# A change to a kernel

A Trainium2 kernel in raw Bass for eight cores. Each change is traced through the code before it is run; then its result is given, and at the end why.

## The inputs

From the reference program:

~~~python
D_MODEL = 1024
BATCH = 1
SEQ = 2048
DEPTH = 1
D_MIX = D_MODEL
D_CONV = D_MIX // 2
CONV_KERNEL = 31
D_GLA_V = D_MIX - D_CONV
D_GLA_K = D_GLA_V // 2
GLA_HEADS = 4
HEAD_K = D_GLA_K // GLA_HEADS
HEAD_V = D_GLA_V // GLA_HEADS
GATE_RANK = 16
GATE_TAU = 16.0
CHUNK = 64
D_FF = ((8 * D_MODEL + 3 * 256 - 1) // (3 * 256)) * 256
D_IN = 2 * D_CONV + 2 * D_GLA_K + 2 * D_GLA_V + GATE_RANK
EPS = 1e-6
kernel_name = "hybrid_conv_gla_adaln_block"
_drawn_inputs = setup_inputs
def setup_inputs(seed: int = 0) -> dict:
    key = jax.random.key(seed)
    ks = jax.random.split(key, 20)
    f32 = jnp.float32
    def nrm(k, shape, scale):
        return jax.random.normal(k, shape, f32) * scale
    return {
        "x": nrm(ks[0], (BATCH, SEQ, D_MODEL), 1.0),
        "c": nrm(ks[1], (BATCH, D_MODEL), 1.0),
        "w_ada": nrm(ks[2], (DEPTH, D_MODEL, 6 * D_MODEL), D_MODEL ** -0.5),
        "b_ada": nrm(ks[3], (DEPTH, 6 * D_MODEL), 0.02),
        "g_mix": 1.0 + nrm(ks[4], (DEPTH, D_MODEL), 0.02),
        "w_in": nrm(ks[5], (DEPTH, D_MODEL, D_IN), D_MODEL ** -0.5),
        "conv_w": nrm(ks[6], (DEPTH, CONV_KERNEL, D_CONV), CONV_KERNEL ** -0.5),
        "conv_b": nrm(ks[7], (DEPTH, D_CONV), 0.02),
        "ln_g": 1.0 + nrm(ks[8], (DEPTH, D_CONV), 0.02),
        "ln_b": nrm(ks[9], (DEPTH, D_CONV), 0.02),
        "w_a2": nrm(ks[10], (DEPTH, GATE_RANK, D_GLA_K), GATE_RANK ** -0.5),
        "b_a2": nrm(ks[11], (DEPTH, D_GLA_K), 0.02),
        "gla_norm_g": 1.0 + nrm(ks[12], (DEPTH, HEAD_V), 0.02),
        "w_out": nrm(ks[13], (DEPTH, D_MIX, D_MODEL), D_MIX ** -0.5),
        "g_ffn": 1.0 + nrm(ks[14], (DEPTH, D_MODEL), 0.02),
        "w_ffn_in": nrm(ks[15], (DEPTH, D_MODEL, 2 * D_FF), D_MODEL ** -0.5),
        "w_ffn_out": nrm(ks[16], (DEPTH, D_FF, D_MODEL), D_FF ** -0.5),
        "w_ada_final": nrm(ks[17], (D_MODEL, 2 * D_MODEL), D_MODEL ** -0.5),
        "b_ada_final": nrm(ks[18], (2 * D_MODEL,), 0.02),
        "g_final": 1.0 + nrm(ks[19], (D_MODEL,), 0.02),
    }
def setup_inputs(seed=0):
    import zlib
    import numpy as np
    out = dict(_drawn_inputs(seed))
    spreads = {}
    factors = {'g_mix': 4.868,
     'conv_b': 48.919,
     'ln_g': 64.0,
     'ln_b': 64.0,
     'b_a2': 8.0,
     'gla_norm_g': 8.0,
     'g_ffn': 15.584,
     'g_final': 9.499,
     'b_ada_final': 3.147}
    for name, (base, spread) in spreads.items():
        noise = np.random.default_rng([zlib.crc32(name.encode()), seed]).standard_normal(out[name].shape)
        drawn = base * np.exp(spread * noise) if base else spread * noise
        out[name] = __import__('jax').numpy.asarray(drawn.astype(out[name].dtype))
    for name, factor in factors.items():
        out[name] = (out[name] * factor).astype(out[name].dtype)
    return out
~~~

## The kernel

This version passes the check below. Parts that the changes do not touch are left out, as marked.

~~~python
from contextlib import ExitStack
import numpy as np
import concourse.bass as bass
from concourse import mybir
ALU = mybir.AluOpType
ACT = mybir.ActivationFunctionType
F32 = mybir.dt.float32
F32R = mybir.dt.float32r
U8 = mybir.dt.uint8
CORES = 8
P = 128
EPS = 1e-6
GATE_TAU = 16.0
C = 128
LEVELS = [64, 32, 16, 8, 4, 2, 1]
T, D = 2048, 1024
OWN = T // CORES
NCH = OWN // C
TAPS, DC = 31, 512
HALO = TAPS - 1
TH = HALO + OWN
KD = D // P
CT = DC // P
RANK, DK = 16, 256
KT = DK // P
HV, DV = 512, 128
HEADS = HV // DV
HEAD_K = DK // HEADS
DF = 2816
FT = DF // P
PT = (T - OWN) // P
KA = RANK + DK
A = KT * NCH
W = 1024
RAW = 5
SPLIT = 6
AHEAD = 3
NM = 512
SLOTS0 = 5
L = range(len(LEVELS))
CV, CG, Q = 0, DC, 2 * DC
K, V = Q + DK, Q + 2 * DK
OG = V + HV
AL = OG + HV
FIRST = (["a", "k0", "k1", "q0", "q1"] + [f"{s}{j}" for j in range(CT) for s in ("cg", "cv")]
         + [f"v{i}" for i in range(4)])
EARLIER = [n for i in range(PT + 1) for n in [f"xt{i}"] * (i < PT) + [f"xn{i - 1}"] * (i > 0)]
GATES = [f"og{j}" for j in range(CT)]
WOUT = [f"wo{k}" for k in range(KD)]
FFN = [f"{s}{f}" for f in range(FT) for s in ("ga", "up", "dn")]
STREAM = FIRST + EARLIER + GATES + WOUT + FFN
LAG = 2
USED = list(FIRST)
for _i in range(PT + LAG):
    USED += [f"xt{_i}" if _i < PT else f"og{_i - PT}"] + [f"xn{_i - LAG}"] * (_i >= LAG)
USED += GATES[LAG:] + WOUT
for _f in range(FT + 1):
# ... lines 58 to 64 stand in the diff
GT1_LATE = 1
BESIDE_TILE = {2: [("sc2", 6)], 3: [("sc2", 7)]} | {i: [("gt1", i - 4)] for i in range(4, 4 + KD - GT1_LATE)}
BESIDE_OUT = [("gt1", k) for k in range(KD - GT1_LATE, KD)]
BESIDE_FFN = {m * 6 + j: [(LATE[3 + m], 2 * j), (LATE[3 + m], 2 * j + 1)] for m in range(3) for j in range(KD // 2)}
FREED = ([(n + AHEAD + RAW, s) for n in sorted(BESIDE_OWN) for s in BESIDE_OWN[n]]
         + [(PLACE[f"xn{i}"] + RAW, s) for i in sorted(BESIDE_TILE) for s in BESIDE_TILE[i]]
         + [(PLACE["ga0"], s) for s in BESIDE_OUT]
         + [(PLACE[f"dn{f}"] + 3 + RAW, s) for f in sorted(BESIDE_FFN) for s in BESIDE_FFN[f]])
SUMS = [s for _, s in FREED]
WV_AFTER = ["xn3", "xn5", "xn7", "xn9"]
WV_PART = KD // len(WV_AFTER)
VECS = [("c", KD), ("sh1", KD), ("sc1", KD), ("sh2", KD), ("sc2", KD), ("g_mix", KD), ("g_ffn", KD), ("conv_b", CT),
        ("ln_g", CT), ("ln_b", CT), ("gla_g", 1), ("taps", TAPS * CT)]
COL, NCOL = {}, 0
for _name, _n in VECS:
    COL[_name] = NCOL
    NCOL += _n
class Line:
    def __init__(self, sem, names):
        self.sem, self.names, self.next = sem, list(names), 0
        self.at = {n: i + 1 for i, n in enumerate(self.names)}
    def done(self, instruction, name):
        assert self.names[self.next] == name, (self.names[self.next], name)
        self.next = (self.next + 1) % len(self.names)
        instruction.then_inc(self.sem, 1)
    def wait(self, engine, name, unit=0):
        value = unit * len(self.names) + self.at[name]
        if value > 0:
            engine.wait_ge(self.sem, value)
def build_program():
    nc = bass.Bass("TRN2", target_bir_lowering=False)
    def dram(name, shape, dtype=F32, kind="ExternalInput"):
        return nc.dram_tensor(name, shape, dtype, kind=kind).ap()
    d_vecs = dram("vecs", [P, NCOL])
    d_eye = dram("eye", [P, P])
    d_later = dram("later", [2, P, P])
    d_valid = dram("valid", [P, PT])
    d_a2 = dram("a2", [RANK + 1, DK])
    d_masks = dram("masks", [P, len(LEVELS) * (C // 2)])
    d_xo = dram("xo", [P, KD, TH])
    d_xown = dram("xown", [NCH, P, D])
    d_wka = dram("wka", [P, KD, KA])
    d_wv = dram("wv", [P, KD, HV])
    d_ada = dram("ada", [8, KD, P, D])
    d_rows = dram("rows", [5, P, D])
    d_win = dram("win", [len(FIRST) + len(GATES), P, W])
    d_xt = dram("xt", [PT, P, W])
    d_xn = dram("xn", [PT, P, W])
    d_wout = dram("wout", [KD, P, W])
    d_wfi = dram("wfi", [2 * FT, P, W])
    d_wfo = dram("wfo", [FT, P, W])
    d_out = dram("y", [OWN, D], kind="ExternalOutput")
    def source(name):
        s, i = name.rstrip("0123456789"), int(name.lstrip("abcdefghijklmnopqrstuvwxyz") or 0)
        if name in FIRST:
            return d_win[FIRST.index(name)]
        return {"og": lambda: d_win[len(FIRST) + i], "xt": lambda: d_xt[i], "xn": lambda: d_xn[i],
                "wo": lambda: d_wout[i], "ga": lambda: d_wfi[i], "up": lambda: d_wfi[FT + i],
                "dn": lambda: d_wfo[i]}[s]()
    with ExitStack() as ctx:
        def sem(name):
            return ctx.enter_context(nc.semaphore(name))
        base = (nc.sbuf_base + 63) // 64 * 64
        room = (nc.sbuf_usable_end - base - 64) // 4 * 4
        ctx.enter_context(nc.sbuf_tensor("arena", [P, room // 4], F32))
        class Region:
            end = 0
            def __init__(self, size):
                self.base = self.next = Region.end
                Region.end += (size + 63) // 64 * 64
                self.limit = Region.end
            def restart(self, at=0):
                self.next = self.base + at
                return self
            def put(self, name, shape, dtype=F32):
                size = int(np.prod(shape)) * (1 if dtype == U8 else 4)
                t = nc.alloc_sbuf_tensor_at(name, [P, *shape], dtype, offset=base + self.next)
                self.next += (size + 31) // 32 * 32
                assert self.next <= self.limit, (name, self.next, self.limit)
                return t
# ... lines 145 to 276 left out
        split_hi, split_lo_v, split_lo_p, used = (sem(n) for n in ("split_hi", "split_lo_v", "split_lo_p", "used"))
# ... lines 278 to 292 left out
        PROJ = [n for n in FIRST if n[0] != "v"] + [f"vn{n}" for n in range(NCH)]
# ... lines 294 to 296 left out
        og_a = Line(sem("og_a"), GATES)
# ... lines 298 to 352 left out
        def split(engine, name):
            if name in BY_POOL:
                engine.wait_ge(split_lo_p, [n for n in STREAM if n in BY_POOL].index(name) + 1)
            else:
                engine.wait_ge(split_lo_v, [n for n in STREAM if n not in BY_POOL].index(name) + 1)
        def through(engine, name):
            engine.wait_ge(used, RELEASED[name])
        def accumulated(engine, line, quarter, last):
            if quarter == QUARTERS[-1]:
                through(engine, last)
            else:
                line.wait(engine, quarter)
        def products(engine, name):
            through(engine, "v3" if name[:2] == "vn" else name)
        block = ctx.enter_context(nc.Block())
        @block.sync
        def _(sp):
            def stream(name):
                n = PLACE[name]
                if n >= RAW:
                    split(sp, STREAM[n - RAW])
                sp.dma_start(raw[:, n % RAW], source(name)).then_inc(loaded[n % RAW], 16)
            def matrices(s):
                m, k = SUMS[s]
                if s >= 2:
                    before = SUMS[s - 2]
                    ada_v.wait(sp, f"{before[0]}{before[1]}")
                sp.dma_start(ada[:, s % 2], d_ada[2 + LATE.index(m), k]).then_inc(ada_in[s % 2], 16)
            sp.dma_start(vecs[:], d_vecs).then_inc(vecs_in, 16)
            sp.dma_start(xo[:], d_xo).then_inc(xo_in, 16)
            for m, name in enumerate(M01):
                for k in range(KD):
                    n = m * KD + k
                    if n >= SLOTS0:
                        before = f"{M01[(n - SLOTS0) // KD]}{(n - SLOTS0) % KD}"
                        m0_v.wait(sp, before)
                    sp.dma_start(ada0[:, n % SLOTS0], d_ada[m, k]).then_inc(ada0_in[n % SLOTS0], 16)
            for n in range(2):
                stream(STREAM[n])
            for to, of in ((eye[:], d_eye), (later[:], d_later[0]), (upto[:], d_later[1]), (valid[:], d_valid),
                           (a2[0:RANK + 1, :], d_a2)):
                sp.dma_start(to, of).then_inc(const_in, 16)
            stream(STREAM[2])
            xn_p.wait(sp, "ss3")
            sp.dma_start(mask_in[:], d_masks).then_inc(masks_in, 16)
            for n in range(3, RAW):
                stream(STREAM[n])
            sp.dma_start(wka[:], d_wka).then_inc(wka_in, 16)
            for s in range(2):
                matrices(s)
            following = 2
            for n in range(RAW, len(STREAM)):
                stream(STREAM[n])
                if STREAM[n] in WV_AFTER:
                    gl_p.wait(sp, f"lev{L[-1]}")
                    part = WV_AFTER.index(STREAM[n])
                    k = slice(part * WV_PART, (part + 1) * WV_PART)
                    sp.dma_start(wv[:, k], d_wv[:, k]).then_inc(wv_in, 16)
                while following < len(SUMS) and FREED[following - 2][0] <= n:
                    matrices(following)
                    following += 1
            assert following == len(SUMS)
            for name, n, columns in (("0", 0, slice(0, D)), ("10", 1, half(0)), ("11", 1, half(1))):
                out_v.wait(sp, name)
                sp.dma_start(d_out[chunk(n), columns], e_out[:, n, columns]).then_inc(out_done, 16)
            sp.wait_ge(out_done, 16 * 3)
        @block.gpsimd
        def _(pool):
            def second_part(name):
                if name not in BY_POOL:
                    return
                n = PLACE[name]
                pool.wait_ge(split_hi, n + 1)
                pool.tensor_tensor(lo[:, n % SPLIT], raw[:, n % RAW], hi[:, n % SPLIT].bitcast(F32),
                                   ALU.subtract).then_inc(split_lo_p, 1)
            zero_p.done(pool.memset(qd[:], 0.0), "qd")
            xn_a.wait(pool, "rstd")
            for k in range(KD):
                xr_p.done(pool.tensor_tensor(xo[:, k], xo[:, k], xrs[:], ALU.mult), f"xr{k}")
            xn_p.wait(pool, "ss3")
            zero_p.done(pool.memset(st[:], 0.0), "st")
# ... lines 434 to 440 stand in the diff
                    zero_p.done(pool.memset(ql[:], 0.0), "ql")
            set_v.wait(pool, "ksum")
            for i in range(PT + LAG):
                if 1 <= i <= PT:
                    j = i - 1
                    pool.wait_ge(e_gh, i)
                    if j == 0:
                        gl_v.wait(pool, f"pick{L[-1]}")
# ... lines 449 to 456 stand in the diff
                    qd_p.done(pool.tensor_tensor(qd[:], qd[:], g_ecum[:].rearrange("p (a o t) -> p a o t", a=A, o=1)
                                                 .to_broadcast([P, A, 2, C]), ALU.mult), "qd")
                if 2 <= i:
                    j = i - 2
                    pool.wait_ge(ev_k, j + 1)
# ... lines 462 to 469 stand in the diff
                second_part(name)
# ... lines 471 to 478 stand in the diff
                x2_p.done(pool.tensor_tensor(e_out[:, n, half(h)], x1[:, n, half(h)], rows[:, 1, half(h)], ALU.mult), f"g{n}{h}")
        @block.scalar
        def _(act):
            def first_part(name):
                n = PLACE[name]
                act.wait_ge(loaded[n % RAW], 16 * (n // RAW + 1))
                if n >= SPLIT:
                    through(act, STREAM[n - SPLIT])
                act.activation(hi[:, n % SPLIT], raw[:, n % RAW], ACT.Copy).then_inc(split_hi, 1)
            def earlier_rstd(i, part):
                n = PLACE[f"xn{i}"]
                if part == 0:
                    act.wait_ge(loaded[n % RAW], 16 * (n // RAW + 1))
                    if i < 2:
                        through(act, STREAM[n - 1 - SPLIT])
                    elif i == 2:
                        gl_p.wait(act, f"lev{L[-1]}")
                    squares = hi[:, (n - 1) % SPLIT] if i < 2 else e_sqo[:]
                    e_sq.done(act.activation(squares, raw[:, n % RAW], ACT.Square, accum_out=e_ssq[:, i:i + 1]), "sq")
                else:
                    e_sq.wait(act, "sq", i)
                    e_sq.done(act.activation(e_rstd[:, i:i + 1], e_ssq[:, i:i + 1], ACT.Ln, scale=1.0 / D, bias=eps[:]), "ln")
                    e_sq.wait(act, "ln", i)
                    e_sq.done(act.activation(e_rstd[:, i:i + 1], e_rstd[:, i:i + 1], ACT.Exp, scale=-0.5), "rstd")
            def own_first_part(k):
                gain_v.wait(act, f"sh1-{k // 2}")
                h_a.wait(act, f"gain{k}")
                h_a.done(act.activation(h_hi[:, k], xo[:, k], ACT.Identity, bias=mods["m_sh1"][:, k:k + 1]), f"hi{k}")
            act.wait_ge(vecs_in, 16)
            set_a.done(act.activation(cact[:], vecs[:, COL["c"]:COL["c"] + KD], ACT.Silu), "cact")
            set_v.wait(act, "eps")
            act.wait_ge(xo_in, 16)
            for q in range(4):
                if q:
                    xn_p.wait(act, f"ss{q - 1}")
                xn_a.done(act.activation(xsq[:], xo[:, 2 * q:2 * q + 2], ACT.Square), f"sq{q}")
            xn_p.wait(act, "ss3")
            xn_a.done(act.activation(xrs[:], bank[7][:, 0:TH], ACT.Ln, scale=1.0 / D, bias=eps[:]), "ln")
            xn_a.wait(act, "ln")
            xn_a.done(act.activation(xrs[:], xrs[:], ACT.Exp, scale=-0.5), "rstd")
            gain_v.wait(act, "gain1")
            for k in range(KD):
                xr_p.wait(act, f"xr{k}")
                h_a.done(act.activation(xo[:, k], xo[:, k], ACT.Copy, scale=mods["gain1"][:, k:k + 1]), f"gain{k}")
            first_part(STREAM[0])
            for k in range(2):
                own_first_part(k)
            first_part(STREAM[1])
            act.wait_ge(const_in, 16 * CONSTS)
            set_v.wait(act, "ones")
            for name, to, of in (("later", later_r, later), ("upto", upto_r, upto)):
                set_a.done(act.activation(to[:], of[:], ACT.Copy), name)
            for k in range(2, KD):
                own_first_part(k)
                if k == 5:
                    first_part(STREAM[2])
            def fold(k0, k1):
                for k in range(k0, k1):
                    gain_v.wait(act, "gain1")
                    act.wait_ge(wka_in, 16)
                    wk_a.done(act.activation(wk_hi[:, k], wka[:, k], ACT.Copy, scale=mods["gain1"][:, k:k + 1]), f"hi{k}")
            def own_gate():
                gl_p.wait(act, "z")
                gl_a.done(act.activation(g_tmp[:], bank[4][:], ACT.Abs), "abs")
                gl_a.wait(act, "abs")
                gl_a.done(act.activation(g_tmp[:], g_tmp[:], ACT.Exp, scale=-1.0), "exp")
                gl_a.wait(act, "exp")
                gl_a.done(act.activation(g_tmp[:], g_tmp[:], ACT.Ln, bias=ones[:, 0:1]), "ln")
            def own_queries():
                proj_a.wait(act, "q1")
                zero_p.wait(act, "qd")
                for e in range(2):
                    r = slice(e * HEAD_K, (e + 1) * HEAD_K)
                    gl_a.done(act.activation(qd[r, :, e], g_q[r, :].rearrange("p (a t) -> p a t", t=C), ACT.Copy), f"qb{e}")
            def own_decays():
                gl_v.wait(act, f"cum{A - 1}")
                gl_v.wait(act, "la")
                gl_a.done(act.activation(g_ecum[:], g_cum[:], ACT.Exp), "ecum")
                for a in range(A):
                    c = slice(a * C, (a + 1) * C)
# ... lines 559 to 593 left out
            for n, name in enumerate(FIRST):
                if STREAM[n + AHEAD] in FIRST + ["xt0"]:
                    first_part(STREAM[n + AHEAD])
# ... lines 597 to 631 left out
            for i in range(PT + LAG):
# ... lines 633 to 638 left out
                for name in {PT - 1: [f"xn{i}"], PT: [], PT + 1: ["og3"]}.get(i, [f"xt{i + 1}"]):
# ... lines 640 to 662 left out
                if i < PT - 1:
                    first_part(f"xn{i}")
                if 1 <= i <= PT:
                    act.wait_ge(ev_k, j + 1)
                    if j >= 2:
                        through(act, f"xn{j - 2}")
# ... lines 669 to 690 left out
            through(act, f"xt{PT - 1}")
# ... lines 692 to 721 left out
            first_part("ga0")
            first_part("up0")
# ... lines 724 to 727 left out
            first_part("dn0")
# ... lines 729 to 731 left out
            for f in range(FT):
                for s in ("ga", "up"):
                    if f + 1 < FT:
# ... lines 735 to 739 left out
                if f + 1 < FT:
                    first_part(f"dn{f + 1}")
# ... lines 742 to 752 left out
                if f >= 2:
                    through(act, f"dn{f - 2}")
# ... lines 755 to 758 left out
        def _(dve):
            def second_part(name):
                if name in BY_POOL:
                    return
                n = PLACE[name]
                dve.wait_ge(split_hi, n + 1)
                dve.tensor_tensor(lo[:, n % SPLIT], raw[:, n % RAW], hi[:, n % SPLIT].bitcast(F32),
                                  ALU.subtract).then_inc(split_lo_v, 1)
# ... lines 767 to 799 left out
            second_part(STREAM[0])
# ... lines 801 to 914 left out
            for n, name in enumerate(FIRST):
                if STREAM[n + AHEAD] in FIRST + ["xt0"]:
                    second_part(STREAM[n + AHEAD])
                if name in BY_V:
                    conv_input(name)
                for m, k in BESIDE_OWN.get(n, []):
                    vector_step(m, k)
                if n in beside:
                    beside[n]()
                if 5 <= n < 5 + len(LEVELS) + 1:
                    mask(n - 5)
            set_v.done(dve.memset(e_at[0:RANK + 1, :], 1.0), "eaT")
            set_v.done(dve.memset(e_ksum[:], 0.0), "ksum")
            def conv_norm(step):
                if step == -1:
                    dve.wait_ge(ep_r, PT)
                    for j in range(CT):
                        conv_v.wait(dve, f"{j}t{TAPS - 1}")
                    for to, of, name in ((csq[0], (conv[:, 0], conv[:, 1]), "c01"), (csq[1], (conv[:, 2], conv[:, 3]), "c23"),
                                         (crs[:], (csq[0], csq[1]), "sum")):
                        if name == "sum":
                            ln_v.wait(dve, "c23")
                        ln_v.done(dve.tensor_tensor(to, *of, ALU.add), name)
                elif step == 0:
                    ln_p.wait(dve, "mean")
                    for j in range(CT):
                        ln_v.done(dve.scalar_tensor_tensor(conv[:, j], bank[3][:, 0:OWN], -1.0 / DC, conv[:, j],
                                                           ALU.mult, ALU.add), f"d{j}")
                    for to, of, name in ((csq[0], csq[1], "q01"), (csq[2], csq[3], "q23"), (csq[0], csq[2], "squares")):
                        ln_a.wait(dve, f"q{CT - 1}")
                        if name == "squares":
                            ln_v.wait(dve, "q23")
                        ln_v.done(dve.tensor_tensor(to, to, of, ALU.add), name)
                elif step == 1:
                    ln_a.wait(dve, "rstd")
                    for j in range(CT):
                        ln_v.wait(dve, f"d{j}")
                        ln_v.done(dve.tensor_tensor(conv[:, j], conv[:, j], crs[:], ALU.mult), f"n{j}")
                else:
                    for j in range(CT):
                        ln_a.wait(dve, f"hi{j}")
                        ln_v.done(dve.tensor_tensor(yc_lo[:, j], conv[:, j], yc_hi[:, j].bitcast(F32), ALU.subtract), f"lo{j}")
            def row_sum(to, name, h, b):
                dve.wait_ge(row_in[{"gt1": 0, "gt2": 1, "scf": 2, "shf": 3}[name]], 16)
                sum_p.wait(dve, f"{name}-{h}")
                row_v.done(dve.tensor_tensor(to[:, half(h)], b[:], to[:, half(h)], ALU.add), f"{name}-{h}")
            def convolve(first, count):
                for n in range(first, min(first + count, TAPS * CT)):
                    k, j = divmod(n, CT)
                    tap = vec("taps", k * CT + j)
                    if k == 0:
                        proj_v.wait(dve, f"cv{j}")
                        ins = dve.tensor_scalar(conv[:, j], u[:, j, 0:OWN], tap, vec("conv_b", j), ALU.mult, ALU.add)
                    else:
                        conv_v.wait(dve, f"{j}t{k - 1}")
                        ins = dve.scalar_tensor_tensor(conv[:, j], u[:, j, k:k + OWN], tap, conv[:, j], ALU.mult, ALU.add)
                    conv_v.done(ins, f"{j}t{k}")
            def second_gain():
                sum_p.wait(dve, "sc2")
                gain_v.done(dve.tensor_tensor(mods["m_sc2"][:], bank[3][:, 0:KD], vecs[:, COL["sc2"]:COL["sc2"] + KD], ALU.add), "sc2")
                gain_v.wait(dve, "sc2")
                gain_v.done(dve.scalar_tensor_tensor(mods["gain2"][:], mods["m_sc2"][:], 1.0,
                                                     vecs[:, COL["g_ffn"]:COL["g_ffn"] + KD], ALU.add, ALU.mult), "gain2")
            def earlier_gate(i):
                gate = e_la[:, i % 2]
                if i >= 2:
                    dve.wait_ge(ep_gl, i - 1)
                e_g.wait(dve, "abs", i)
                ev_g.done(dve.tensor_scalar(gate, bank[i % 2][:, 0:DK], 0.0, 1.0 / GATE_TAU, ALU.min, ALU.mult), "min")
                some_convolution(0)
                e_g.wait(dve, "ln", i)
                ev_g.wait(dve, "min", i)
                ev_g.done(dve.scalar_tensor_tensor(gate, e_tmp[:], -1.0 / GATE_TAU, gate, ALU.mult, ALU.add), "la")
            def some_convolution(place):
                convolve(some_convolution.done, CONV_STEPS[place])
                some_convolution.done += CONV_STEPS[place]
            some_convolution.done = 0
            for i in range(PT + LAG):
                j = i - 1
                if 2 <= i <= PT:
# ... lines 995 to 1000 stand in the diff
                    if i >= 2:
                        dve.wait_ge(ev_k, i - 1)
                        dve.wait_ge(ep_t, i - 1)
                    if i == 0:
                        gain_v.wait(dve, "cb")
                    dve.scalar_tensor_tensor(e_ka[:, i % 2], bank[i % 2][:, 0:KA], e_rstd[:, i:i + 1], cb[:],
                                             ALU.mult, ALU.add).then_inc(ev_ka, 1)
                if i == 0:
                    own_picks(0, len(LEVELS))
                    earlier_gate(0)
                    own_diagonal()
                if i in (PT - 1, PT):
                    second_part(f"og{i - PT + 1}")
                else:
                    some_convolution(2)
                if 1 <= i <= PT:
                    dve.wait_ge(e_e, j + 1)
# ... lines 1018 to 1023 stand in the diff
                    some_convolution(3)
                if 1 <= i <= PT:
                    dve.wait_ge(e_h, j + 1)
                    dve.wait_ge(ev_k, j + 1)
                    if j >= 2:
                        through(dve, f"xn{j - 2}")
                    dve.scalar_tensor_tensor(e_lo[:, j % 2], e_dec[:, j % 2], e_rstd[:, j:j + 1], e_hi[:, j % 2].bitcast(F32),
                                             ALU.mult, ALU.subtract).then_inc(ev_lo, 1)
                if i == PT - 2:
                    second_gain()
            convolve(some_convolution.done, TAPS * CT)
            conv_norm(-1)
            through(dve, f"xn{PT - 1}")
            for k in range(KD):
                s_a.wait(dve, f"t{k}")
                s_v.done(dve.scalar_tensor_tensor(mt[:, k], m_bank[k], mods["gain1"][:, k:k + 1], mt[:, k], ALU.mult, ALU.add), f"mt{k}")
            conv_norm(0)
            second_part("wo0")
            s_p.wait(dve, "kv")
            s_a.wait(dve, "s")
            for f in range(KT):
                ins = dve.scalar_tensor_tensor(state1[:, f], state0[:, f], g_ecum[:, (f * NCH + 1) * C - 1:(f * NCH + 1) * C],
                                               bank[2][:, (KT + f) * DV:(KT + f + 1) * DV], ALU.mult, ALU.add)
            s_v.done(ins, "s1")
            conv_norm(1)
            second_part("wo2")
            conv_norm(2)
            second_part("wo4")
            for m, k in BESIDE_OUT:
                vector_step(m, k)
            for n in range(NCH):
                if n == 1:
                    second_part("wo6")
                s_a.wait(dve, f"rstd{n}")
                s_v.done(dve.tensor_scalar(rs[:, n], rs[:, n], vec("gla_g"), HEAD_K ** -0.5, ALU.mult, ALU.mult), f"g{n}")
                og_a.wait(dve, f"og{CT - 1}")
                s_v.wait(dve, f"g{n}")
                s_v.done(dve.tensor_tensor(rs[:, n].rearrange("p (h t) -> p h t", h=HEADS),
                                           rs[:, n].rearrange("p (h t) -> p h t", h=HEADS), sog[:, :, chunk(n)], ALU.mult), f"sog{n}")
                s_v.wait(dve, f"sog{n}")
                s_v.done(dve.tensor_tensor(oy[:, n], bank[0 if n == 0 else 3][:], rs[:, n], ALU.mult), f"y{n}")
                s_a.wait(dve, f"hi{n}")
                s_v.done(dve.tensor_tensor(yg_lo[:, :, chunk(n)], oy[:, n].rearrange("p (h t) -> p h t", h=HEADS),
                                           yg_hi[:, :, chunk(n)].bitcast(F32), ALU.subtract), f"lo{n}")
                row_sum(gt1, "gt1", n, bank[1])
            second_part("ga0")
            second_part("up0")
            def residual(line, gains, n, h, step):
                if step == 0:
                    line.done(dve.tensor_tensor(gated[:, 2 * n + h], out_bank[n][h][:], gains[:, half(h)], ALU.mult), f"m{n}{h}")
                else:
                    line.wait(dve, f"m{n}{h}")
                    line.done(dve.tensor_tensor(x1[:, n, half(h)], x1[:, n, half(h)], gated[:, 2 * n + h], ALU.add), f"x{n}{h}")
            dve.wait_ge(xown_in, 16)
            row_v.wait(dve, "gt1-1")
            s_p.wait(dve, "s")
            for n, h in QUARTER:
                accumulated(dve, wo_p, f"{n}{h}", WOUT[-1])
                for step in range(2):
                    residual(x1_v, gt1, n, h, step)
            gain_v.wait(dve, "gain2")
            gain_v.wait(dve, "sh2")
            def ffn_input(k):
                x1_p.wait(dve, f"t{NCH - 1}{k // 2}")
                if k >= 4:
                    h2_a.wait(dve, f"hi{k - 4}")
                    if k % 2:
                        h2_p.wait(dve, f"lo{k - 4}")
                    else:
# ... lines 1093 to 1098 stand in the diff
                if k % 2 == 0:
                    h2_a.wait(dve, f"hi{k}")
                    h2_v.done(dve.tensor_tensor(h2_lo[:, k], h2t[:, k % 4], h2_hi[:, k].bitcast(F32), ALU.subtract), f"lo{k}")
                if k + 2 < KD:
                    ffn_input(k + 2)
            for f in range(FT):
                if f - 1 - ROW_AFTER in ROW_STEPS:
                    i, h = divmod(ROW_STEPS.index(f - 1 - ROW_AFTER), 2)
                    row_sum(rows[:, i], LATE[3 + i], h, bank[3])
                for s in ("ga", "up"):
                    if f + 1 < FT:
                        second_part(f"{s}{f + 1}")
                ff_a.wait(dve, "silu", f)
                if f >= 2:
                    ff_a.wait(dve, "hi", f - 2)
                    ff_v.wait(dve, "lo", f - 2)
                ff_v.done(dve.tensor_tensor(af[:, f % 2], bank[f % 3][:, OWN:2 * OWN], sil[:, f % 2], ALU.mult), "a")
                if f + 1 < FT:
                    second_part(f"dn{f + 1}")
                ff_a.wait(dve, "hi", f)
                ff_v.done(dve.tensor_tensor(act_lo[:, f % 2], af[:, f % 2], act_hi[:, f % 2].bitcast(F32), ALU.subtract), "lo")
                for m, k in BESIDE_FFN.get(f, []):
                    vector_step(m, k)
                if f in ROW_STEPS[::2]:
                    m = LATE[3 + ROW_STEPS.index(f) // 2]
                    row_a.wait(dve, m)
                    if m != "gt2":
                        sum_p.wait(dve, f"{LATE[LATE.index(m) - 1]}-1")
                    row_v.done(dve.tensor_tensor(p_lo[:], pacc[:], p_hi[:].bitcast(F32), ALU.subtract), f"{m}-lo")
                if f == ROW_STEPS[-1] + ROW_AFTER + 2:
                    row_v.wait(dve, "scf-1")
                    dve.wait_ge(row_in[4], 16)
                    row_v.done(dve.scalar_tensor_tensor(rows[:, 1], rows[:, 1], 1.0, rows[:, 3], ALU.add, ALU.mult), "gf")
            row_v.wait(dve, "gf")
            def finish(n, columns, name):
                x2_a.wait(dve, f"rstd{n}")
                out_v.done(dve.scalar_tensor_tensor(e_out[:, n, columns], e_out[:, n, columns], n_rstd[:, NCH + n:NCH + n + 1],
                                                    rows[:, 2, columns], ALU.mult, ALU.add), name)
            x1_v.wait(dve, f"x{QUARTERS[-1]}")
            for n in range(NCH):
                for step in range(2):
                    for h in range(2):
                        if step == 0:
                            accumulated(dve, dn_p, f"{n}{h}", f"dn{FT - 1}")
                        residual(x2_v, rows[:, 0], n, h, step)
            x2_v.wait(dve, f"x{n}{h}")
            x2_v.done(dve.tensor_tensor(e_out[:, n, half(h)], x1[:, n, half(h)], rows[:, 1, half(h)], ALU.mult), f"g{n}{h}")
            x2_p.wait(dve, "g01")
            finish(0, slice(0, D), "0")
            x2_p.wait(dve, "g10")
            finish(1, half(0), "10")
            x2_v.wait(dve, "g11")
            finish(1, half(1), "11")
        @block.tensor
        def _(pe):
            def made(name):
                split(pe, name)
                return PLACE[name] % SPLIT
            def free(ins, name):
                free.count += 1
                assert RELEASED[name] == free.count, name
                ins.then_inc(used, 1)
            free.count = 0
            def three(out, terms, start=True, stop=True):
                for n, (w1, w2, r1, r2) in enumerate(terms):
                    pe.matmul(out, w1, r1, start=start and n == 0, stop=False)
                    pe.matmul(out, w1, r2, start=False, stop=False)
                    ins = pe.matmul(out, w2, r1, start=False, stop=stop and n == len(terms) - 1)
                return ins
            set_v.wait(pe, "ones")
            for q in range(4):
                xn_a.wait(pe, f"sq{q}")
                for k in range(2):
                    ins = pe.matmul(bank[7][:, 0:TH], ones[:], xsq[:, k], start=(q == k == 0), stop=(q == 3 and k == 1))
                xn_p.done(ins, f"ss{q}")
            def column_sum(out, acc, line, name):
                for j in range(KD):
                    ins = pe.matmul(out[:, j:j + 1], acc[:, j * P:(j + 1) * P], ones[:, 0:1], start=True, stop=True)
                line.done(ins, name)
            m0_v.wait(pe, f"sc1{KD - 1}")
# ... lines 1179 to 1252 left out
            for n, name in enumerate(FIRST):
# ... lines 1254 to 1268 left out
            def earlier_project(i):
                s = made(f"xt{i}")
# ... lines 1271 to 1281 left out
                free(ins, f"xt{i}")
# ... lines 1283 to 1304 left out
            def earlier_update(i, part):
                s = made(f"xn{i}")
# ... lines 1307 to 1356 left out
            for i in range(1, PT + LAG):
# ... lines 1358 to 1371 left out
                if i >= LAG:
                    free(earlier_update(i - LAG, 1), f"xn{i - LAG}")
# ... lines 1374 to 1466 left out
            def narrow(f, n, h):
                s = made(f"dn{f}")
                ff_v.wait(pe, "lo", f)
                return three(out_bank[n][h][:], [(act_hi[:, f % 2, chunk(n)], act_lo[:, f % 2, chunk(n)],
                                                  hi[:, s, half(h)], lo[:, s, half(h)])], start=f == 0, stop=f == FT - 1)
            for f in range(FT):
                if f >= 3:
                    ff_v.wait(pe, "a", f - 3)
                if f == 0:
                    widen(f, ["ga0", "up0"])
                else:
# ... lines 1478 to 1481 left out
                    free(ins, f"dn{f - 1}")
# ... lines 1483 to 1485 left out
            for n, h in QUARTER:
                ins = narrow(FT - 1, n, h)
                if (n, h) == QUARTER[-1]:
                    free(ins, f"dn{FT - 1}")
# ... lines 1490 to 1499 left out
def kernel(x, c, w_ada, b_ada, g_mix, w_in, conv_w, conv_b, ln_g, ln_b, w_a2, b_a2, gla_norm_g, w_out, g_ffn,
# ... lines 1501 to 1512 left out
    for name in FIRST + GATES:
# ... lines 1514 to 1518 left out
    blocks = [wv[:, 2 * int(n[1]):2 * int(n[1]) + 2].reshape(P, W) if n[0] == "v" else tile(heads[n]).reshape(P, W)
              for n in FIRST + GATES]
# ... lines 1521 to 1523 left out
    shared = {
# ... lines 1525 to 1536 left out
        "wfi": wfi.reshape(KD, P, 2 * FT, P).transpose(2, 1, 0, 3).reshape(2 * FT, P, W),
        "wfo": np.asarray(w_ffn_out[0]).reshape(FT, P, W),
    }
    shared = {n: np.ascontiguousarray(a) for n, a in shared.items()}
    before = np.concatenate([np.zeros((T - OWN, D), x.dtype), x], axis=0)
    maps = []
    for core in range(CORES):
# ... lines 1544 to 1546 left out
        maps.append({**shared,
# ... lines 1548 to 1550 left out
                     "xn": np.ascontiguousarray(earlier),
                     "xt": np.ascontiguousarray(earlier.reshape(PT, P, KD, P).transpose(0, 3, 2, 1).reshape(PT, P, W))})
# ... lines 1553 to 1555 left out
~~~

## The check

Each version is built for the chip and then run in the instruction-level simulator with its race detector on. The run must end, and the outputs must be finite and agree with the reference within bounds. A version can fail by a data race, a semaphore race, a deadlock, NaN or inf, wrong values, a read of memory that it has not written, or a refusal by the build. The simulator fills memory that was never written with NaN and refuses most reads of bytes that still belong to an earlier tile. The race detector takes semaphore waits and drains, with what follows from them, as order. Queue order serves between TensorE's matmuls and transposes, except in the row-tile case below; on another engine it does not order a compute instruction's write after an earlier compute instruction's read, whatever the distance. It also counts as data races, when nothing orders them, two engines on one PSUM bank and 32-partition quadrant, reads included; two matmuls from different row tiles of one tiling mode into one bank and quadrant; and two Pool instructions in which different Q7 cores both read or both write the same 16 partitions, the cores being counted from each operand's start partition. A wait on an engine's compute instruction covers its earlier compute instructions. Most reads of SBUF or PSUM bytes last written under another tensor's name are refused, padding included.

## Change 1, to the kernel above

~~~diff
--- before.py
+++ after.py
@@ -58,7 +58,7 @@
     USED += ([f"ga{_f}", f"up{_f}"] if _f < FT else []) + ([f"dn{_f - 1}"] if _f else [])
 PLACE = {name: n for n, name in enumerate(STREAM)}
 RELEASED = {name: n + 1 for n, name in enumerate(USED)}
-BY_POOL = set(FIRST[1:] + EARLIER + GATES[2:] + WOUT[1::2] + ["ga0", "up0"] + [n for n in FFN if n[:2] == "dn"])
+BY_POOL = set(FIRST[1:] + GATES[2:] + WOUT[1::2] + ["ga0", "up0"])
 LATE = ["sh2", "sc2", "gt1", "gt2", "scf", "shf"]
 BESIDE_OWN = ({0: [("sh2", 0), ("sh2", 1)], 7: [("sh2", 7)]} | {n: [("sh2", n + 1)] for n in range(1, 6)}
               | {n: [("sc2", n - 11)] for n in range(11, 17)})
@@ -434,7 +434,7 @@
             for n in range(AHEAD):
                 second_part(STREAM[n])
             for n, name in enumerate(FIRST):
-                if STREAM[n + AHEAD] in FIRST + ["xt0"]:
+                if STREAM[n + AHEAD] in FIRST:
                     second_part(STREAM[n + AHEAD])
                 if n == 3:
                     m0_p.wait(pool, f"sh1-{KD // 2 - 1}")
@@ -449,8 +449,6 @@
                     if j >= 2:
                         pool.wait_ge(ep_r, j)
                     pool.tensor_tensor(la_lo[:, j % 2], e_la[:, j % 2], la_hi[:, j % 2].bitcast(F32), ALU.subtract).then_inc(ep_gl, 1)
-                if i + 1 < PT:
-                    second_part(f"xt{i + 1}")
                 if i == 1:
                     gl_p.wait(pool, "diag1")
                     gl_a.wait(pool, "ecum")
@@ -462,8 +460,6 @@
                     if j:
                         pool.wait_ge(es_p, j)
                     pool.tensor_tensor(e_ksum[:], e_ksum[:], e_dec[:, j % 2], ALU.add).then_inc(es_p, 1)
-                if i < PT:
-                    second_part(f"xn{i}")
                 if i >= PT - 1:
                     second_part(f"og{i - PT + 1}")
             for name in GATES[CT - 1:] + WOUT + FFN[:2]:
@@ -471,8 +467,6 @@
             for k in range(1, KD, 2):
                 h2_a.wait(pool, f"hi{k}")
                 h2_p.done(pool.tensor_tensor(h2_lo[:, k], h2t[:, k % 4], h2_hi[:, k].bitcast(F32), ALU.subtract), f"lo{k}")
-            for f in range(FT):
-                second_part(f"dn{f}")
             row_v.wait(pool, "gf")
             for n, h in QUARTER[:-1]:
                 x2_v.wait(pool, f"x{n}{h}")
@@ -995,6 +989,8 @@
                     earlier_gate(j)
                 if i > 1:
                     some_convolution(1)
+                if i + 1 < PT:
+                    second_part(f"xt{i + 1}")
                 if i < PT:
                     e_sq.wait(dve, "rstd", i)
                     through(dve, f"xt{i}")
@@ -1018,6 +1014,8 @@
                     dve.wait_ge(ev_ka, j + 1)
                     dve.scalar_tensor_tensor(e_dec[:, j % 2], e_ka[:, j % 2, RANK:KA], valid[:, j:j + 1], e_dec[:, j % 2],
                                              ALU.mult, ALU.mult).then_inc(ev_k, 1)
+                if i < PT:
+                    second_part(f"xn{i}")
                 for m, k in BESIDE_TILE.get(i, []):
                     vector_step(m, k)
                 if i in CONV_TILES:
@@ -1093,6 +1091,7 @@
                         h2_v.wait(dve, f"lo{k - 4}")
                 h2_v.done(dve.tensor_scalar(h2t[:, k % 4], bank[1 + k // 2][:, k % 2 * OWN:(k % 2 + 1) * OWN],
                                             mods["gain2"][:, k:k + 1], mods["m_sh2"][:, k:k + 1], ALU.mult, ALU.add), f"t{k}")
+            second_part("dn0")
             ffn_input(0)
             ffn_input(1)
             for k in range(KD):
~~~

### Trace

1. The hunks, in order.
 - `BY_POOL` loses EARLIER and all dn names, so `split` sends their waits to `split_lo_v`.
 - Pool's FIRST loop drops xt0.
 - Pool's tile loop drops `second_part(f"xt{i + 1}")` and `second_part(f"xn{i}")`.
 - Pool drops its dn loop.
 - DVE's tile loop gains xt{i+1} before the `rstd` wait.
 - The same loop gains xn{i} after the `ev_k` increment.
 - DVE gains dn0 before `ffn_input(0)`.
 - Buffers touched: `raw` (5 slots), `hi` and `lo` (6 slots).

2. Places and counts. FIRST has 17 names, so PLACE[xt0]=17. EARLIER has 28 names and ends …xt12, xn11, xt13, xn12, xn13, with PLACE[xn13]=44. Then og0=45, og3=48, wo0=49. `split` counts non-Pool names in STREAM order: a=1, xt0=2, …, xn12=28, xn13=29, og0=30, og1=31. The count is meaningful only if DVE increments in that same order.

3. Does Pool's remaining order agree with its own count? FIRST[1:] comes from the FIRST loop. og2 comes from i=15, og0 and og1 returning at `if name not in BY_POOL`. Then og3, odd wo, ga0 and up0 follow. This matches STREAM.

4. Who now does xt0? DVE's kept line `if STREAM[n + AHEAD] in FIRST + ["xt0"]` at n=14 gives index 17, xt0. It follows `second_part(STREAM[0])`, so the counts are 1, then 2. The dropped Pool call leaves no gap.

5. DVE's tile loop, first trips. i=0: xt1 (3), xn0 (4). i=1: xt2 (5), xn1 (6). STREAM reads xt0, xt1, xn0, xt2, xn1, so this agrees. Middle trip i=7: xt8, xn7, in order. At i=12: xt13 (27), xn12 (28).

6. Trip i=13=PT-1, the last with `i < PT`. `if i + 1 < PT` is false. The next `second_part` call in program order stands in `if i in (PT - 1, PT): second_part(f"og{i - PT + 1}")`, which runs og0. og0 is outside `BY_POOL`, since only GATES[2:] is in it. Only afterwards, past the `e_e` wait and the `ev_k` increment, comes the added `second_part(f"xn{i}")`, which is xn13. So og0 makes increment 29 and xn13 makes increment 30, the reverse of STREAM.

7. Does anyone rely on 29 meaning xn13? SP's `stream("wo0")` has n=49 and executes `split(sp, STREAM[44])`, that is `split_lo_v >= 29`, then sends DMA into `raw[:, 49 % 5]`, slot 4. xn13 lives in `raw[:, 44 % 5]`, slot 4 too. The wait passes once og0's subtract (slot 0) completes. DVE's xn13 subtract, which reads slot 4, is still to come behind `dve.wait_ge(e_e, j + 1)`.

8. Can another SP wait order it? og0 waits on xt12, og1 on xn11, og2 on xt13, og3 on xn12: all at 28 or below. FREED's tile entries end at PLACE[xn10]+RAW, whose DVE step comes before xn13, and BESIDE_OUT starts at PLACE[ga0], after wo0 is sent. WV_AFTER ends at xn9. Nothing orders the wo0 DMA write after DVE's read of xn13's raw slot. ACT's reads of that slot are covered, because og0's subtract waited for `split_hi`.

9. Could og0's wait hang instead? It needs `split_hi >= 46`; ACT's og0 first part needs xn10 released and og0 loaded, both independent of DVE's xn13 subtract. ACT's exact place for og0 is left out. That DVE wait stood there before the change.

10. PE's `made("xn13")` also accepts 29 early. Its further waits lie in left-out lines; an `ev_lo` wait there would cover the lo read, so that side stays undecided. og0's consumers wait for 30, which includes both subtractions.

11. Are the slot waits of the moved subtractions kept? `dve.wait_ge(split_hi, n + 1)` follows ACT's `through(act, STREAM[n - SPLIT])`, so `lo` is free. All operands are SBUF tensors of the same form DVE already subtracts.

12. The dn names: DVE does dn0, then ga1, up1, dn1 and so on, as STREAM runs; ga0 and up0 are Pool's. dn0 waits on ACT's `first_part("dn0")`. Lines 724 to 727 before it are left out, so whether ACT waits there on DVE's later `ffn_input` cannot be read. In any case this comes after tile 13.

13. Does the inversion make a semaphore race? Both increments come from one engine in queue order, so the value sequence is fixed; only its meaning is wrong. The damage is to memory: a DMA write to raw slot 4 against an unfinished DVE read.

14. Weighing: the wo0 load and the xn13 subtract are unordered on every schedule, so the detector should report this whether or not the bytes are spoilt. Wrong values would be its consequence. A possible dn0 stall is unseen and later. The forecast is a data race.

Verdict before the run: it fails with a data race (chance of passing: 4 in 100).

### Result

The version failed with a data race.

~~~text
RaceCondition: Single-core race (core 0)
READ(raw_63) without proper synchronization with prior op WRITE(raw_63) that updates loaded4 to 160, but this READ only waited on loaded4 >= 144. The prior op is SDMA packets on HWDGE queue of SP (qSPDynamicHW) engines 0,1,2,3,4,5,6,7,8,9,10,11,12,13,14,15 (#103 on engine 0).
Prior Instruction I-332 :  SP DMACopy out=[dt.float32@raw_63_set+4096:[[5120, 128], [1, 1024]]] in=[dt.float32@wout_set:[[1024, 128], [1, 1024]]] queue=qSPDynamicHW mode=Copy oob_is_err=True cce_op=AluOpType.bypass single_packet=False ant_dge_precooked=True  update:S[loaded4]+=16
Current Instruction I-2671 : DVE TensorTensor out=[dt.float32r@lo_65_set+2048:[[6144, 128], [1, 1024]]] in=[dt.float32@raw_63_set+4096:[[5120, 128], [1, 1024]], dt.float32@hi_64_set+2048:[[6144, 128], [1, 1024]]] op=AluOpType.subtract  update:S[split_lo_v]++1
~~~

## Trying a fix

Steps 6 and 7 found this race. I-2671 is the xn13 subtract: lo offset 2048 is slot 2 = 44 % 6, and 144 = 16 * (44 // 5 + 1). I-332 loads wo0 into raw slot 4 and raises loaded4 to 160. The repair must put xn13's increment before og0's. Step 12's dn0 wait is likely the same kind of misplacement, so it moves too.

~~~diff
--- before.py
+++ after.py
@@ -1007,4 +1007,6 @@
                     own_diagonal()
                 if i in (PT - 1, PT):
+                    if i == PT - 1:
+                        second_part(f"xn{i}")
                     second_part(f"og{i - PT + 1}")
                 else:
@@ -1015,5 +1017,5 @@
                     dve.scalar_tensor_tensor(e_dec[:, j % 2], e_ka[:, j % 2, RANK:KA], valid[:, j:j + 1], e_dec[:, j % 2],
                                              ALU.mult, ALU.mult).then_inc(ev_k, 1)
-                if i < PT:
+                if i < PT - 1:
                     second_part(f"xn{i}")
                 for m, k in BESIDE_TILE.get(i, []):
@@ -1092,5 +1094,4 @@
                 h2_v.done(dve.tensor_scalar(h2t[:, k % 4], bank[1 + k // 2][:, k % 2 * OWN:(k % 2 + 1) * OWN],
                                             mods["gain2"][:, k:k + 1], mods["m_sh2"][:, k:k + 1], ALU.mult, ALU.add), f"t{k}")
-            second_part("dn0")
             ffn_input(0)
             ffn_input(1)
@@ -1101,4 +1102,5 @@
                 if k + 2 < KD:
                     ffn_input(k + 2)
+            second_part("dn0")
             for f in range(FT):
                 if f - 1 - ROW_AFTER in ROW_STEPS:
~~~

DVE now raises split_lo_v to 29 with xn13 and 30 with og0, so SP's wait for 29 covers the slot 4 read. The xn13 wait for split_hi >= 45 is implied by og0's >= 46, so it adds no stall. After the h2 loop, dn0 needs 60, and ga1 next needs 61 anyway. Counts keep STREAM order. What remains is an ordering in left-out PE or ACT lines that leaned on Pool, which seems a small risk. Chance of passing: 87 in 100.

The patched version passed the check.

The pass bears out that xn13 must be counted before og0; the patched version was not run on a chip. The first two hunks cure the fault. The other two move dn0 behind the h2 loop, giving up its early place. No run tested that move alone, and it rests on a guess at left-out ACT lines. "the same kind of misplacement" is false: dn0 stood in STREAM order, before ga1, in both places.

## Why change 1 failed

The deciding rule is the code's counting: `split` turns a block's position in STREAM into a count of `split_lo_v`, so DVE must make its increments in STREAM order. Before the change Pool did xn13, and `split_lo_p` followed Pool's own order.

A chip would be exposed too: a semaphore is the only order between this DMA and the read, and the code's wait is met too early. The subtract may then use wo0's data with xn13's `hi` (not run).

The trace in hindsight. The forecast was right, and steps 6 to 8 decided it. No other printed SP wait closes the gap. Step 3 credits all of FIRST[1:] to Pool's FIRST loop, though k0 and k1 come from the loop over `range(AHEAD)` before it, in the same order. Steps 9, 10 and 12 rested partly on left-out lines and said so. On the dn0 stall doubted in step 12: the failing version stopped at the race, and the patched version moved the call. Step 10's early acceptance by PE is cured by the same reordering, whether or not left-out waits covered it.

To carry over. When work moves to another engine and its waits are counts derived from a list, write out that engine's whole increment order through the last loop trips, where a different branch may insert another counted step, and compare it with the list.
